# A change to a kernel

A Trainium2 kernel in raw Bass. Each change is traced through the code before it is run; then its result is given, and at the end why.

## The inputs

From the reference program:

~~~python
D_MODEL = 1024
BATCH = 1
SEQ = 512
DEPTH = 2
DEC_BATCH = 8
DEC_SEQ = 8
PAST_LEN = 1024
PAGE_SIZE = 128
N_MIXERS = 2
N_CONV_LAYERS = (DEPTH + 1) // 2
N_NSA_LAYERS = DEPTH // 2
D_CONV = D_MODEL
CONV_W = 31
N_HEADS = 16
N_KV = 4
N_REP = N_HEADS // N_KV
HEAD_DIM = D_MODEL // N_HEADS
ROT_DIM = HEAD_DIM // 4
ROPE_THETA = 500000.0
L_CMP = 32
STRIDE = L_CMP // 2
CMP_HID = 2 * HEAD_DIM
L_SEL = 64
N_TOP = 16
WINDOW = 512
Q_BLOCK = 64
Q_DIM = N_HEADS * HEAD_DIM
KV_DIM = N_KV * HEAD_DIM
GATE_DIM = 3 * N_HEADS
D_IN_NSA = Q_DIM + 6 * KV_DIM + GATE_DIM
D_FF = 4 * D_MODEL
D_PLE = 256
EPS = 1e-6
NEG = -1e30
FORCE = 1e6
kernel_name = 'hybrid_conformer_conv_nsa_decoder_step'
~~~

The reference program's inputs, by name, type and shape:

~~~text
x_prompt: float32 [1, 512, 1024]
x_sample: float32 [8, 8, 1024]
cache_cmp: float32 [1, 80, 128, 2, 4, 64]
cache_sel: float32 [1, 80, 128, 2, 4, 64]
cache_win: float32 [1, 8, 512, 2, 4, 64]
state_conv: float32 [1, 8, 30, 1024]
page_table: int32 [8, 8]
p_prompt: float32 [2, 1, 512, 256]
p_sample: float32 [2, 8, 8, 256]
norm_g: float32 [2, 4, 1024]
w_ff1: float32 [2, 1024, 4096]
w_ff2: float32 [2, 4096, 1024]
w_ple: float32 [2, 256, 1024]
w_ple_gate: float32 [2, 1024, 1024]
b_ple_gate: float32 [2, 1024]
conv_w_pw1: float32 [1, 1024, 2048]
conv_b_pw1: float32 [1, 2048]
conv_w_dw: float32 [1, 31, 1024]
conv_b_dw: float32 [1, 1024]
conv_ln_g: float32 [1, 1024]
conv_ln_b: float32 [1, 1024]
conv_w_pw2: float32 [1, 1024, 1024]
conv_b_pw2: float32 [1, 1024]
nsa_w_in: float32 [1, 1024, 2608]
nsa_w_out: float32 [1, 1024, 1024]
nsa_cmp_pe: float32 [1, 2, 32, 64]
nsa_cmp_w1: float32 [1, 2, 32, 64, 128]
nsa_cmp_w2: float32 [1, 2, 128, 64]
~~~

## The kernel

This version passes the check below. Parts that the changes do not touch are left out, as marked.

~~~python
import numpy as np
import concourse.bass as bass
import concourse.mybir as mybir
from concourse.alu_op_type import AluOpType as ALU
F32 = mybir.dt.float32
F32R = mybir.dt.float32r
I32 = mybir.dt.int32
ACT = mybir.ActivationFunctionType
AX = mybir.AxisListType
P = 128
D = 1024
SEQ = 512
NB = 8
DT = 8
NS = NB * DT
T = SEQ + NS
HT = T // 2
C = D // P
TAPS = 31
PAST = 1024
PAGES = 8
POOL = 80
KV = 4
REP = 4
HD = 64
FF = 4096
FC = FF // P
WIN = 512
EPS = 1e-6
NEG = -1e30
SCALE = HD ** -0.5
WB = 2048
BLK = 4096
Q4 = 4
PT = SEQ // P
TT = PT + 1
EXT_P = SEQ + TAPS - 1
EXT_S = DT + TAPS - 1
EXT = EXT_P + NB * EXT_S
NCP = 32
NCS = 64
def columns(parts):
    at, n = {}, 0
    for name, width in parts:
        at[name] = (n, n + width)
        n += width
    return at, n
PAR, NPAR = columns([("norm_g", 64), ("b_ple", 16), ("b_pw1", 16), ("w_dw", 8 * TAPS), ("b_dw", 8), ("ln_g", 8),
                     ("ln_b", 8), ("b_pw2", 8), ("pe", 2 * 16)])
CON, NCON = columns([("ident", P), ("mean", P), ("pick", 4 * P), ("eps", 1), ("cos", T), ("sin", T), ("causal", P),
                     ("same_q", P), ("cmp_add", PT * NCP), ("cmp_mul", PT * NCP), ("new_add", NB * NS),
                     ("win_add", DT), ("block_no", 16), ("own_kv", 256)])
def mlp_stages(layer):
    return [s for n in range(Q4) for s in ((f"up{layer}{n}", C, "A" * C),
                                           (f"down{layer}{n}", C, ("A" if n == 0 else "D") * C))]
STAGES = ([("pw1", 16, "A" * 16), ("taps", 3, "DAA"), ("pw2", C, "A" * C)] + mlp_stages(0) + [("ple0", C, "A" * C), ("gate0", C, "A" * C),
          ("q", C, "A" * C), ("kv_cmp", 4, "A" * 4), ("k_rot", 4, "A" * 4), ("gates", 1, "A"), ("v_tok", 2 * TT, "A" * 2 * TT),
          ("gates_t", 1, "A"), ("out", C, "A" * C)] + mlp_stages(1)
          + [("ple1", C, "A" * C), ("gate1", C, "A" * C)])
FIRST, FREED = {}, []
_n = {"A": 0, "D": 0}
for _name, _count, _who in STAGES:
    FIRST[_name] = len(FREED)
# ... lines 64 to 66 left out
STAGED = {name: C * n for n, name in enumerate(
    ["conv", "silu", "mlp0", "hid00", "hid01", "hid02", "hid03", "x0", "nsa", "attn",
     "mlp1", "hid10", "hid11", "hid12", "hid13", "x1"])}
INPUT = {"pw1": "conv", "pw2": "silu", "gate0": "x0", "gate1": "x1", "q": "nsa", "kv_cmp": "nsa", "k_rot": "nsa",
         "v_tok": "nsa", "out": "attn"}
for _l in range(2):
    for _q in range(Q4):
        INPUT[f"up{_l}{_q}"] = f"mlp{_l}"
        INPUT[f"down{_l}{_q}"] = f"hid{_l}{_q}"
RAW_OF = {name: C * n for n, name in enumerate(
    ["conv", "mlp0", "hid00", "hid01", "hid02", "hid03", "nsa", "mlp1", "hid10", "hid11", "hid12", "hid13"])}
W_STAGES = ([("pw1", 8), ("pw2", 4)] + [(s, 4) for s, _, _ in mlp_stages(0)] + [("gate0", 4), ("q", 4), ("kv_cmp", 2),
            ("k_rot", 2), ("v_tok", 2), ("out", 4)] + [(s, 4) for s, _, _ in mlp_stages(1)] + [("gate1", 4)])
W_OF, W_END, BLOCKS = {}, [], []
for _s, _c in W_STAGES:
    W_OF[_s] = len(W_END)
    _per = TT if _s == "v_tok" else 2
# ... lines 84 to 94 left out
QT = T // 4
WARM = 4
HALF = 8
SIZE = {"w": WB, "w1": BLK, "ple": WB, "cmp_pages": BLK, "sel_pages": BLK, "win_k": BLK // 4, "win_v": BLK // 4}
B_OF = {b: i for i, b in reversed(list(enumerate(BLOCKS)))}
RAW, SPLIT, RING = 0, 2 * WB, 6 * WB
# ... lines 101 to 113 left out
LAST_THERE, LOADED = [], []
# ... lines 115 to 126 left out
DIRECT = (3, 7)
def adds(n):
    return (C - 1) * sum((a in DIRECT) == (n in DIRECT) for a in range(n))
TAP_TILES = [(C - 3, 19, TAPS), (C - 2, 0, TAPS), (C - 1, 0, TAPS)]
LATE = [C - 3, C - 1]
EARLY = [m for m in range(C) if m not in LATE]
DIAGONALS = [(i, m, j) for i, (m, a, b) in enumerate(TAP_TILES) for j in range(a, b)]
PAIRS = [(c, r, n) for c in range(C) for r in range(2) for n in range(PT)]
PER_C = 2 * PT
def t_group(b, k):
    return 5 * b + k - (b > 0)
def program(nc, ext, out):
    from contextlib import ExitStack
    with ExitStack() as ctx:
        def sb(name, shape, dt=F32):
            return ctx.enter_context(nc.sbuf_tensor(name, shape, dt))
        def sem(name):
            return ctx.enter_context(nc.semaphore(name))
        arena = [16512]
        def at_byte(name, shape, byte, dt=F32):
            return nc.alloc_sbuf_tensor_at(name, shape, dt, offset=byte)
        def sb(name, shape, dt=F32):
            n = 4 * int(np.prod(shape[1:]))
            byte = arena[0]
            arena[0] += (n + 31) // 32 * 32
            return at_byte(name, shape, byte, dt)
# ... lines 153 to 161 left out
        ha = sb("ha", [P, C * T + NS], F32R)
# ... lines 163 to 172 left out
        sq = sb("sq", [P, 4, T])
        sq_sum = sb("sq_sum", [P, T])
# ... lines 175 to 235 left out
        gate_rows = nc.dram_tensor("gate_rows", (NS, 48), F32, kind="Internal").ap()
        ps = ctx.enter_context(nc.psum_tensor("ps", [P, 8, 512], F32))
        STAT = ps[:, 6:8, 0:HT]
        def STAT_Q(n):
            if n in DIRECT:
                return ps[:, 2 * ((FIRST["up00" if n == 3 else "up10"] + 2) % 3), 0:QT]
            return ps[:, 6, HT:HT + QT]
        def split_input(name):
            return (hb, ha) if name == "attn" else (hid_hi, hid_lo) if name.startswith("hid") else (ha, hb)
        def chunk(a, k, lo=0, n=T):
            return a[:, k * T + lo:k * T + lo + n]
        def block_at(i, lo, n):
            return ring[:, PLACE[i][0] + lo:PLACE[i][0] + lo + n]
        def window(b):
            return attn_t[:, 4 * (b % 2):4 * (b % 2) + 4, 0:SEQ]
        def slot(t):
            return ps[:, 2 * (t % 3):2 * (t % 3) + 2, 0:HT]
        def halves(ap):
            return ap.rearrange("p (a t) -> p a t", a=2)
        def sample_rows(m):
            return conv_in[:, m, EXT_P:].rearrange("p (b t) -> p b t", t=EXT_S)
        def pcol(name, i):
            a = PAR[name][0] + i
            return par[:, a:a + 1]
        def tab(name):
            a, b = CON[name]
            return con[:, a:b]
# ... lines 263 to 269 left out
        tile_done = sem("tile_done")
        act_freed = sem("act_freed")
        dve_freed = sem("dve_freed")
        freed = {"A": act_freed, "D": dve_freed}
        sq_ready = sem("sq_ready")
        sq_added = sem("sq_added")
        sq_taken = sem("sq_taken")
        sq_summed = sem("sq_summed")
        y_added = sem("y_added")
        mean_ready = sem("mean_ready")
        std_ready = sem("std_ready")
# ... lines 281 to 283 left out
        w_ready = sem("w_ready")
        raw_ready = sem("raw_ready")
        hi_ready = sem("hi_ready")
        lo_ready = sem("lo_ready")
        wg_hi_ready, wg_ready = sem("wg_hi_ready"), sem("wg_ready")
        silu_done = sem("silu_done")
        pad_zero = sem("pad_zero")
        x_ready = sem("x_ready")
        glu_done = sem("glu_done")
        tap_products = sem("tap_products")
        sample_conv = sem("sample_conv")
        diag_ready = sem("diag_ready")
        diag_used = sem("diag_used")
# ... lines 297 to 334 left out
        def prompt_convolved(engine, m):
            if m < C - 2:
                engine.wait_ge(conv_done, m + 1)
            else:
                engine.wait_ge(act_freed, FREED[FIRST["taps"] + m - (C - 3)][1])
            engine.wait_ge(sample_conv, m + 1)
# ... lines 341 to 428 left out
        def _(pool):
# ... lines 430 to 432 left out
            def sample_products(m):
                pool.wait_ge(glu_done, 2 * m + 2)
                pool.wait_ge(state_in, 16 * C)
                if m > 0:
                    pool.wait_ge(sample_conv, m)
                es = sample_rows(m)
                rows = es[:, :, 0:TAPS]
                windows = bass.AP(tensor=rows.tensor, offset=rows.offset,
                                  ap=[rows.ap[0], rows.ap[1], [1, DT], [1, TAPS]])
                a = PAR["w_dw"][0] + TAPS * m
                taps = par[:, a:a + TAPS].rearrange("p (b t j) -> p b t j", b=1, t=1).to_broadcast((P, NB, DT, TAPS))
                nc.gpsimd.tensor_tensor(tap_prod, windows, taps, ALU.mult).then_inc(tap_products, 1)
            pool.wait_ge(consts_in, 32)
            def split_weights(first, last):
                for j in range(first, last):
                    k = PLACE[B_OF["w", j]][1]
                    pool.wait_ge(w_hi_ready, j + 1)
                    nc.gpsimd.tensor_tensor(w_lo[j % 2][:, :], w_raw[:, k, :], w_hi[j % 2][:, :].bitcast(F32),
                                            ALU.subtract).then_inc(w_ready, 1)
# ... lines 452 to 495 left out
            for i, (c, r, n) in enumerate(PAIRS):
                pool.wait_ge(p_rec, i + 1)
                for e in range(2):
                    rows = p_p[:, i % 4, e, 0:(n + 1) * P]
                    gate = 3 * (2 * c + e) + 1 + r
                    nc.gpsimd.tensor_scalar(rows, rows, rec_p[:, 2 * (i % 4) + e:2 * (i % 4) + e + 1],
                                            gates[:, n, gate:gate + 1], ALU.mult, ALU.mult).then_inc(p_scaled, 1)
            split_weights(W_OF["out"], len(W_END))
        @block.tensor
        def _(pe):
            def slot_free(t):
                if t >= 3:
                    who, n = FREED[t - 3]
                    pe.wait_ge(freed[who], n)
            def block_there(i):
                pe.wait_ge(block_in[PLACE[i][1]], LOADED[i])
            def dense(stage):
                name = INPUT[stage]
                hi, lo = split_input(name)
                def products(m, k, a):
                    j = W_OF[stage] + m // 2
                    at = 2 * P * k + P * (m % 2)
                    wh, wl = w_hi[j % 2][:, at:at + P], w_lo[j % 2][:, at:at + P]
                    to = slot(FIRST[stage] + m)[:, a, :]
                    nc.tensor.matmul(to, wh, chunk(hi, k, a * HT, HT), start=k == 0, stop=False)
                    nc.tensor.matmul(to, wh, chunk(lo, k, a * HT, HT), start=False, stop=False)
                    return nc.tensor.matmul(to, wl, chunk(hi, k, a * HT, HT), start=False, stop=k == C - 1)
                pe.wait_ge(w_ready, W_OF[stage] + 1)
                slot_free(FIRST[stage])
                slot_free(FIRST[stage] + 1)
                for k in range(C):
                    pe.wait_ge(lo_ready, STAGED[name] + k + 1)
                    for m in range(2):
                        for a in range(2):
                            last = products(m, k, a)
                        if k == C - 1:
                            last.then_inc(tile_done, 1)
                for m in range(2, dict((s[0], s[1]) for s in STAGES)[stage]):
                    if m % 2 == 0:
                        pe.wait_ge(w_ready, W_OF[stage] + m // 2 + 1)
                    slot_free(FIRST[stage] + m)
                    for a in range(2):
                        for k in range(C):
                            last = products(m, k, a)
                    last.then_inc(tile_done, 1)
            def ple(layer, norm):
                i = B_OF["ple", layer]
                block_there(i)
                pe.wait_ge(ple_loaded, 16 * (layer + 1))
                w = w_raw[:, PLACE[i][1], :].rearrange("p (k c) -> p k c", k=2)
                for m in range(C):
                    if m == 1:
                        spread(norm)
                    t = FIRST[f"ple{layer}"] + m
                    slot_free(t)
                    for a in range(2):
                        for k in range(2):
                            last = nc.tensor.matmul(slot(t)[:, a, :], w[:, k, m * P:(m + 1) * P],
                                                    ple_in[:, k, a * HT:(a + 1) * HT], start=k == 0, stop=k == 1)
                    last.then_inc(tile_done, 1)
            def mlp(layer):
                for n in range(Q4):
                    dense(f"up{layer}{n}")
                    dense(f"down{layer}{n}")
            def stats(n):
                if n >= 1:
                    pe.wait_ge(std_ready, n)
                if n not in DIRECT:
                    pe.wait_ge(sq_added, adds(n) + C - 1)
                for m in range(C if n in DIRECT else 1):
                    src, end = sq_sum[:, :], 0
                    if n in DIRECT:
                        pe.wait_ge(sq_ready, C * n + m + 1)
                        src, end = sq[:, (C * n + m) % 4, :], C - 1
                    for i in range(4):
                        last = nc.tensor.matmul(STAT_Q(n)[32 * i:32 * i + 32, :], tab("mean")[:, 0:32],
                                                src[:, QT * i:QT * (i + 1)], start=m == 0, stop=m == end)
                    last.then_inc(sq_summed if m == end else sq_taken, 1)
            def spread(n):
                pe.wait_ge(rstd_ready, n + 1)
                for i in range(4):
                    at = QT * (i % 2)
                    last = nc.tensor.matmul(STAT[:, i // 2, at:at + QT], tab("pick")[:, P * i:P * (i + 1)], rstd_q[:, :],
                                            start=True, stop=True)
                last.then_inc(rstd_out, 1)
# ... lines 581 to 585 left out
            for n, (i, m, j) in enumerate(DIAGONALS):
# ... lines 587 to 592 left out
                nc.tensor.matmul(ps[:, 2 * (t % 3), :], diag[:, n % 18, :], conv_in[:, m, j:j + SEQ], start=first,
                                 stop=end).then_inc(tile_done if end else diag_used, 1)
            pe.wait_ge(conv_done, C - 2)
            pe.wait_ge(y_added, len(EARLY) - 1)
# ... lines 597 to 601 left out
                    last = nc.tensor.matmul(STAT[:, a, :], tab("mean"), src[:, a * HT:(a + 1) * HT],
                                            start=i == 0, stop=i == len(LATE))
            last.then_inc(mean_ready, 1)
            stats(1)
            spread(1)
            dense("pw2")
            stats(2)
            spread(2)
            stats(3)
            spread(3)
            mlp(0)
            stats(4)
            ple(0, 4)
            dense("gate0")
            stats(5)
            spread(5)
# ... lines 618 to 769 left out
            def t_slot(n):
                if n >= 2:
                    b, k = [(b, k) for b in range(NB + 1) for k in range(5) if (b, k) != (0, 4)][n - 2]
                    if k == 4:
                        pe.wait_ge(t_fin, b)
                    else:
                        pe.wait_ge(t_out, 4 * b + k + 1)
                return ps[:, 4 + n % 2, :]
            def finish_s(b, n):
                to = t_slot(n)
                pe.wait_ge(acc_ready, b + 1)
                for g in range(2):
                    last = nc.tensor.transpose(to[:, 128 * g:128 * g + 128], acc_s[:, b % 2, 128 * g:128 * g + 128], tab("ident"))
                last.then_inc(t_mm, 1)
# ... lines 784 to 820 left out
            def p_scores(i):
                c, r, n = PAIRS[i]
                if i >= 2:
                    pe.wait_ge(p_exp, i - 1)
                for e in range(2):
                    part = slice(64 * e, 64 * e + 64)
                    last = nc.tensor.matmul(ps[:, 2 * (i % 2) + e, 0:(n + 1) * P], q_rot[part, c, n * P:(n + 1) * P],
                                            k_rot[part, 2 * r + c // 4, 0:(n + 1) * P], start=True, stop=True)
                last.then_inc(p_mm, 1)
            def p_transpose(i):
                n = PAIRS[i][2]
                for e in range(2):
                    pe.wait_ge(p_scaled, 2 * i + e + 1)
                    if i >= 1:
                        pe.wait_ge(pt_out[e], i)
                    for j in range(n + 1):
                        last = nc.tensor.transpose(ps[:, 4 + e, 128 * j:128 * j + 128],
                                                   p_p[:, i % 4, e, 128 * j:128 * j + 128], tab("ident"))
                    last.then_inc(pt_mm[e], 1)
# ... lines 840 to 857 left out
            N = len(PAIRS)
# ... lines 859 to 862 left out
                    p_transpose(i - 3)
                if i >= 4:
                    p_out(i - 4)
            dense("out")
            stats(6)
            spread(6)
            stats(7)
            spread(7)
            mlp(1)
            stats(8)
            ple(1, 8)
            dense("gate1")
        @block.scalar
        def _(act):
            split_done = set()
            def split_weight(j):
                i = B_OF["w", j]
                k = PLACE[i][1]
                if j >= 2:
                    act.wait_ge(tile_done, W_END[j - 2])
                act.wait_ge(block_in[k], LOADED[i])
                nc.scalar.activation(w_hi[j % 2][:, :], w_raw[:, k, :], ACT.Copy).then_inc(w_hi_ready, 1)
                split_done.add(j)
            def tile(stage, m):
                t = FIRST[stage] + m
                per = TT if stage == "v_tok" else 2
                if stage in W_OF and m % per == 0:
                    j = W_OF[stage] + m // per + 1
                    if j != W_OF["out"] and j < len(W_END) and j not in split_done:
                        split_weight(j)
                act.wait_ge(tile_done, t + 1)
                return slot(t)
            def hi_part(name, k, src, src_ready=None):
                hi, _ = split_input(name)
                if src_ready is not None:
                    act.wait_ge(*src_ready)
                nc.scalar.activation(chunk(hi, k), src, ACT.Copy).then_inc(hi_ready, 1)
            def raw(name, k):
                i = STAGED[name] + k
                return sq[:, i % 4, :]
            def norm_hi(name, count, last_reader=None):
                if last_reader is not None:
                    act.wait_ge(tile_done, last_reader)
                for k in range(C):
                    hi_part(name, k, raw(name, k), (raw_ready, count + k + 1))
                    if k == 3 and name in ("mlp0", "mlp1"):
                        split_weight(W_OF["up" + name[3:] + "0"] + 1)
            def square(n, m, src):
                i = C * n + m
                if i >= 4:
                    was_n, was_m = (i - 4) // C, (i - 4) % C
                    if was_n not in DIRECT:
                        act.wait_ge(sq_added, adds(was_n) + max(was_m, 1))
                    elif was_m < C - 1:
                        act.wait_ge(sq_taken, adds(was_n) + was_m + 1)
                    else:
                        act.wait_ge(sq_summed, was_n + 1)
                dst = sq[:, i % 4, :]
                if len(src.shape) == 3:
                    dst = halves(dst)
                nc.scalar.activation(dst, src, ACT.Square).then_inc(sq_ready, 1)
            def std(n):
                act.wait_ge(sq_summed, n + 1)
                nc.scalar.activation(rstd_q[:, :], STAT_Q(n), ACT.Sqrt, bias=tab("eps")).then_inc(std_ready, 1)
            def square_x_chunk(n, update, m):
                act.wait_ge(x_ready, C * update + m + 1)
                square(n, m, x[:, m, :])
            def square_x(n, update):
                for m in range(C):
                    square_x_chunk(n, update, m)
                std(n)
            def to_mix(stage, n, bias=None):
                for m in range(C):
                    p = tile(stage, m)
                    if bias is None:
                        nc.scalar.activation(halves(mix[:, m, :]), p, ACT.Copy).then_inc(act_freed, 1)
                    else:
                        nc.scalar.activation(halves(mix[:, m, :]), p, ACT.Identity, bias=pcol(bias, m)).then_inc(act_freed, 1)
                    act.wait_ge(act_freed, FREED[FIRST[stage] + m][1])
                    square(n, m, mix[:, m, :])
                std(n)
            def mlp(layer, norm):
                for n in range(Q4):
                    name = f"hid{layer}{n}"
                    for m in range(C):
                        p = tile(f"up{layer}{n}", m)
                        i = STAGED[name] + m
                        act.wait_ge(lo_ready, i - 3)
                        nc.scalar.activation(halves(raw(name, m)), p, ACT.Relu).then_inc(act_freed, 1)
                        hi_part(name, m, raw(name, m), (raw_ready, RAW_OF[name] + m + 1))
                    for m in range(C):
                        p = tile(f"down{layer}{n}", m)
                        if n == 0:
                            nc.scalar.activation(halves(mix[:, m, :]), p, ACT.Copy).then_inc(act_freed, 1)
                        if n == Q4 - 1:
                            act.wait_ge(dve_freed, FREED[FIRST[f"down{layer}{n}"] + m][1])
                            square(norm, m, mix[:, m, :])
                std(norm)
            def x_hi(name, update):
                for k in range(C):
                    hi_part(name, k, x[:, k, :], (x_ready, C * update + k + 1))
            def ple(layer):
                for m in range(C):
                    p = tile(f"ple{layer}", m)
                    nc.scalar.activation(halves(emb[:, m, :]), p, ACT.Copy).then_inc(act_freed, 1)
            def gate(layer, norm=None):
                for m in range(C):
                    if m >= 1 and norm is not None:
                        square_x_chunk(norm, 2, m - 1)
                    p = tile(f"gate{layer}", m)
                    nc.scalar.activation(halves(mix[:, m, :]), p, ACT.Sigmoid,
                                         bias=pcol("b_ple", C * layer + m)).then_inc(act_freed, 1)
# ... lines 975 to 983 left out
            def diagonals(first, last):
                for n in range(first, last):
                    i, m, j = DIAGONALS[n]
                    if n >= 18:
                        was, _, tap = DIAGONALS[n - 18]
                        act.wait_ge(diag_used, n - 17 - sum(d[2] == TAPS - 1 for d in DIAGONALS[:n - 17]))
                        if tap == TAPS - 1:
                            act.wait_ge(tile_done, FIRST["taps"] + was + 1)
                    nc.scalar.activation(diag[:, n % 18, :], tab("ident"), ACT.Copy,
                                         scale=pcol("w_dw", TAPS * m + j)).then_inc(diag_ready, 1)
# ... lines 994 to 1006 left out
            for i in range(2):
                t = FIRST["taps"] + 1 + i
                act.wait_ge(tile_done, t + 1)
                nc.scalar.activation(y[:, C - 2 + i, 0:SEQ], ps[:, 2 * (t % 3), :], ACT.Identity,
                                     bias=pcol("b_dw", C - 2 + i)).then_inc(act_freed, 1)
            for m in range(C):
                act.wait_ge(centred, m + 1)
                square(1, m, y[:, m, :])
            std(1)
            for m in range(C):
                act.wait_ge(normed, m + 1)
                i = STAGED["silu"] + m
                act.wait_ge(lo_ready, i - 3)
                nc.scalar.activation(raw("silu", m), y[:, m, :], ACT.Silu, scale=pcol("ln_g", m),
                                     bias=pcol("ln_b", m)).then_inc(silu_done, 1)
                hi_part("silu", m, raw("silu", m), (silu_done, m + 1))
                if m == 3:
                    split_weight(W_OF["pw2"] + 1)
            to_mix("pw2", 2, "b_pw2")
            square_x(3, 0)
            norm_hi("mlp0", RAW_OF["mlp0"], FIRST["up00"])
            mlp(0, 4)
            ple(0)
            x_hi("x0", 1)
            gate(0, 5)
            square_x_chunk(5, 2, C - 1)
            std(5)
            norm_hi("nsa", RAW_OF["nsa"], FIRST["ple0"])
            for stage, dst in (("q", q), ("kv_cmp", kv_cmp), ("k_rot", k_rot)):
                for m in range(C if stage == "q" else 4):
                    p = tile(stage, m)
                    scale = SCALE if stage == "q" else 1.0
                    if stage != "kv_cmp":
                        partners = q_rot[:, m, :] if stage == "q" else sq[:, m, :]
                        if stage == "k_rot" and m == 0:
                            act.wait_ge(lo_ready, STAGED["nsa"] + C)
                        nc.scalar.activation(halves(partners), p, ACT.Copy, scale=scale)
                    nc.scalar.activation(halves(dst[:, m, :]), p, ACT.Copy, scale=scale).then_inc(act_freed, 1)
                if stage != "kv_cmp":
                    act.wait_ge(act_freed, FREED[FIRST[stage] + (C if stage == "q" else 4) - 1][1])
# ... lines 1047 to 1089 left out
            def hid_silu(u):
                act.wait_ge(hid_ab, u + 1)
                nc.scalar.activation(hid_s[:, u % 2, :], hid_s[:, u % 2, :], ACT.Silu).then_inc(hid_ready, 1)
# ... lines 1093 to 1099 left out
            def probs_transposed(n):
                act.wait_ge(w2_mm, 2 * NB)
                act.wait_ge(ct_mm, n + 2)
                nc.scalar.activation(pc_t[:, :, n * P:(n + 1) * P], ps[:, 4 + n % 2, :].rearrange("p (j t) -> p j t", j=4),
                                     ACT.Copy).then_inc(ct_out, 1)
# ... lines 1105 to 1115 left out
            def window_out(b):
                act.wait_ge(s_mm, b + 1)
                if b >= 2:
                    act.wait_ge(t_mm, t_group(b - 2, 3) + 1)
                nc.scalar.activation(p_s[:, b % 2, 1088:1600], ps[:, 2, :], ACT.Copy).then_inc(s_win, 1)
# ... lines 1121 to 1138 left out
            def p_exps(i):
                n = PAIRS[i][2]
                act.wait_ge(p_max, i + 1)
                if i >= 4:
                    act.wait_ge(pt_mm[0], i - 3)
                    act.wait_ge(pt_mm[1], i - 3)
                for e in range(2):
                    col = 2 * (i % 4) + e
                    last = nc.scalar.activation(p_p[:, i % 4, e, 0:(n + 1) * P], ps[:, 2 * (i % 2) + e, 0:(n + 1) * P], ACT.Exp,
                                                bias=nmax_p[:, col:col + 1], accum_out=sum_p[:, col:col + 1])
                last.then_inc(p_exp, 1)
            def p_move(i):
                n = PAIRS[i][2]
                act.wait_ge(pt_mm[0], i + 1)
                if i >= 2:
                    act.wait_ge(po_mm, i - 1)
                nc.scalar.activation(pt_p[:, i % 2, 0, 0:(n + 1) * P], ps[:, 4, 0:(n + 1) * P], ACT.Copy).then_inc(pt_out[0], 1)
            def rows_out(c):
                if c == 0:
                    act.wait_ge(win_stored[0], 16 * (NB // 2))
                    act.wait_ge(win_stored[1], 16 * (NB // 2))
                act.wait_ge(po_mm, PER_C * (c + 1))
                nc.scalar.activation(attn_t[:, c, 0:SEQ], ps[:, 6 + c % 2, :], ACT.Copy).then_inc(ot_out, 1)
            act.wait_ge(t_mm, 5 * NB)
            N = len(PAIRS)
# ... lines 1164 to 1172 left out
                    split_weight(W_OF["out"] + (i - 32) // 8)
            rows_out(C - 1)
            act.wait_ge(ot_out, C)
            for m in range(C):
                hi_part("attn", m, attn_t[:, m, :], (t_fin, NB))
            to_mix("out", 6)
            square_x(7, 3)
            norm_hi("mlp1", RAW_OF["mlp1"], FIRST["up10"])
            mlp(1, 8)
            ple(1)
            x_hi("x1", 4)
            gate(1)
        @block.vector
        def _(dve):
            steps = [0]
            def step(ins):
                steps[0] += 1
                ins.then_inc(dve_step, 1)
                return steps[0]
            def after(n):
                dve.wait_ge(dve_step, n)
            def get_rstd(n):
                dve.wait_ge(std_ready, n + 1)
                nc.vector.reciprocal(rstd_q[:, :], rstd_q[:, :]).then_inc(rstd_ready, 1)
                dve.wait_ge(rstd_out, n + 1)
            def lo_part(name, k, src):
                hi, lo = split_input(name)
                dve.wait_ge(hi_ready, STAGED[name] + k + 1)
                nc.vector.tensor_tensor(chunk(lo, k), src, chunk(hi, k).bitcast(F32), ALU.subtract).then_inc(lo_ready, 1)
            def raw(name, k):
                return sq[:, (STAGED[name] + k) % 4, :]
            def add_square(n, m):
                if m == 0:
                    return
                dve.wait_ge(sq_ready, C * n + m + 1)
                if m > 1:
                    dve.wait_ge(sq_added, adds(n) + m - 1)
                so_far = sq[:, C * n % 4, :] if m == 1 else sq_sum[:, :]
                nc.vector.tensor_tensor(sq_sum[:, :], so_far, sq[:, (C * n + m) % 4, :], ALU.add).then_inc(sq_added, 1)
            def pre_norm(n, g, name):
                get_rstd(n)
                for m in range(C + 1):
                    if m < C:
                        nc.vector.scalar_tensor_tensor(halves(raw(name, m)), halves(x[:, m, :]),
                                                       pcol("norm_g", C * g + m), STAT, ALU.mult, ALU.mult).then_inc(raw_ready, 1)
                    if m >= 1:
                        lo_part(name, m - 1, raw(name, m - 1))
            def mlp(layer, norm):
                for n in range(Q4):
                    name = f"hid{layer}{n}"
                    for m in range(C):
                        dve.wait_ge(act_freed, FREED[FIRST[f"up{layer}{n}"] + m][1])
                        r = raw(name, m)
                        nc.vector.tensor_tensor(r, r, r, ALU.mult).then_inc(raw_ready, 1)
                        lo_part(name, m, r)
                    for m in range(C if n else 0):
                        if n == Q4 - 1 and m >= 1:
                            add_square(norm, m - 1)
                        t = FIRST[f"down{layer}{n}"] + m
                        dve.wait_ge(tile_done, t + 1)
                        dve.wait_ge(act_freed, FREED[FIRST[f"down{layer}0"] + m][1])
                        if n >= 2:
                            dve.wait_ge(dve_freed, FREED[FIRST[f"down{layer}{n - 1}"] + m][1])
                        nc.vector.tensor_tensor(halves(mix[:, m, :]), slot(t), halves(mix[:, m, :]),
                                                ALU.add).then_inc(dve_freed, 1)
                add_square(norm, C - 1)
            def post_norm(n, g):
                get_rstd(n)
                done = []
                for m in range(C + 1):
                    if m < C:
                        done.append(step(nc.vector.scalar_tensor_tensor(
                            halves(mix[:, m, :]), halves(mix[:, m, :]), pcol("norm_g", C * g + m), STAT,
                            ALU.mult, ALU.mult)))
                    if m >= 1:
                        after(done[m - 1])
                        nc.vector.tensor_tensor(x[:, m - 1, :], x[:, m - 1, :], mix[:, m - 1, :],
                                                ALU.add).then_inc(x_ready, 1)
            def ple(layer, norm=None):
                for m in range(C):
                    dve.wait_ge(act_freed, FREED[FIRST[f"gate{layer}"] + m][1])
                    after(step(nc.vector.tensor_tensor(mix[:, m, :], mix[:, m, :], emb[:, m, :], ALU.mult)))
                    nc.vector.tensor_tensor(x[:, m, :], x[:, m, :], mix[:, m, :], ALU.add).then_inc(x_ready, 1)
                    if norm is not None and m >= 1:
                        add_square(norm, m - 1)
                if norm is not None:
                    add_square(norm, C - 1)
# ... lines 1260 to 1266 left out
            def conv_samples(m):
                dve.wait_ge(tap_products, m + 1)
                ys = y[:, m, SEQ:].rearrange("p (b t) -> p b t", t=DT)
                after(step(nc.vector.tensor_reduce(ys, tap_prod, AX.X, ALU.add)))
                nc.vector.tensor_scalar(ys, ys, pcol("b_dw", m), None, ALU.add).then_inc(sample_conv, 1)
# ... lines 1272 to 1304 left out
            for m in range(C + 2):
                if m < C:
                    nc.vector.tensor_tensor(halves(y[:, m, :]), halves(y[:, m, :]), STAT, ALU.subtract).then_inc(centred, 1)
                if m >= 2:
                    add_square(1, m - 2)
            get_rstd(1)
            for m in range(C + 2):
                if m < C:
                    nc.vector.tensor_tensor(halves(y[:, m, :]), halves(y[:, m, :]), STAT, ALU.mult).then_inc(normed, 1)
                if m >= 2:
                    dve.wait_ge(silu_done, m - 1)
                    lo_part("silu", m - 2, raw("silu", m - 2))
            for m in range(C):
                add_square(2, m)
            post_norm(2, 1)
            pre_norm(3, 2, "mlp0")
            mlp(0, 4)
            post_norm(4, 3)
            for m in range(C):
                lo_part("x0", m, x[:, m, :])
            ple(0, 5)
            pre_norm(5, 4, "nsa")
# ... lines 1327 to 1339 left out
            def chain(ins):
                after(step(ins))
# ... lines 1342 to 1354 left out
            def block_queries(src):
                for g in range(2):
                    for e in range(2):
                        part = slice(64 * e, 64 * e + 64)
                        last = nc.vector.tensor_copy(
                            qbd[part, :, g, e, :].rearrange("p b (r i) -> p b r i", r=REP),
                            src[part, 4 * g:4 * g + 4, SEQ:T].rearrange("p r (b i) -> p b r i", b=NB))
                last.then_inc(qbd_ready, 1)
            dve.wait_ge(qbd_zero, 1)
            block_queries(q)
            def groups(n):
                k, w, at = (NB, NCS, 0) if n == 0 else (16, NCP, 8 + 16 * (n - 1))
                pr = pc[n - 1] if n else pc_s
                return (pr.rearrange("p (k w) -> p k w", k=k), cmax[:, at:at + k].rearrange("p (k o) -> p k o", o=1),
                        csum[:, at:at + k].rearrange("p (k o) -> p k o", o=1), (P, k, w))
# ... lines 1370 to 1453 left out
            def heads_out(b, n):
                dve.wait_ge(t_mm, n + 1)
                for g in range(2):
                    lo = 128 * g + 64 * g
                    src = ps[:, 4 + n % 2, lo:lo + 64].rearrange("p (e r i) -> p r i e", e=2, r=REP)
                    last = nc.vector.tensor_reduce(
                        attn_t[:, 4 * g:4 * g + 4, SEQ + DT * b:SEQ + DT * b + DT].rearrange("p r (i o) -> p r i o", o=1),
                        src, AX.X, ALU.add)
                last.then_inc(t_fin, 1)
# ... lines 1463 to 1470 left out
            def p_top(i):
                n = PAIRS[i][2]
                dve.wait_ge(p_mm, i + 1)
                if i >= 4:
                    dve.wait_ge(p_exp, i - 3)
                lo, col = 2 * (i % 2), 2 * (i % 4)
                s = ps[:, lo:lo + 2, n * P:(n + 1) * P]
                chain(nc.vector.tensor_tensor(s, s, tab("causal").rearrange("p (o k) -> p o k", o=1).to_broadcast((P, 2, P)),
                                              ALU.add))
                nc.vector.tensor_reduce(nmax_p[:, col:col + 2].rearrange("p (e o) -> p e o", o=1), ps[:, lo:lo + 2, 0:(n + 1) * P],
                                        AX.X, ALU.max, negate=True).then_inc(p_max, 1)
            def p_sums(i):
                col = 2 * (i % 4)
                dve.wait_ge(p_exp, i + 1)
                if i >= 4:
                    dve.wait_ge(p_scaled, 2 * (i - 3))
                nc.vector.reciprocal(rec_p[:, col:col + 2], sum_p[:, col:col + 2]).then_inc(p_rec, 1)
            def p_move(i):
                n = PAIRS[i][2]
                dve.wait_ge(pt_mm[1], i + 1)
                if i >= 2:
                    dve.wait_ge(po_mm, i - 1)
                nc.vector.tensor_copy(pt_p[:, i % 2, 1, 0:(n + 1) * P], ps[:, 5, 0:(n + 1) * P]).then_inc(pt_out[1], 1)
            N = len(PAIRS)
# ... lines 1495 to 1499 left out
                if i >= 3:
                    p_move(i - 3)
            for m in range(C):
                lo_part("attn", m, attn_t[:, m, :])
            for m in range(C):
                add_square(6, m)
            post_norm(6, 5)
            pre_norm(7, 6, "mlp1")
            mlp(1, 8)
            post_norm(8, 7)
            for m in range(C):
                lo_part("x1", m, x[:, m, :])
            ple(1)
def feature_major(a):
    a = np.asarray(a)
    r = a.reshape(a.shape[:-1] + (a.shape[-1] // P, P))
    n = a.ndim - 2
    return np.ascontiguousarray(np.moveaxis(r, [n, n + 1, n + 2], [n + 2, n + 1, n]))
def weight_blocks(w, width=256):
    k, m = w.shape
    return w.reshape(k // P, P, m // width, width).transpose(2, 1, 0, 3).reshape(m // width, P, -1)
def mlp_blocks(up, down):
    f = FF // Q4
    return [weight_blocks(part) for n in range(Q4) for part in (up[:, f * n:f * n + f], down[f * n:f * n + f])]
HEAD_ORDER = np.arange(D).reshape(2, 2, REP, HD).transpose(0, 2, 1, 3).reshape(-1)
def constants():
    t = np.zeros((P, NCON), np.float32)
    def put(name, v):
        a, b = CON[name]
        t[:v.shape[0], a:b] = v.reshape(v.shape[0], -1)
# ... lines 1530 to 1539 left out
    pos = np.concatenate([np.arange(SEQ), np.tile(PAST + np.arange(DT), NB)]).astype(np.float32)
# ... lines 1541 to 1559 left out
    put("block_no", np.tile(np.arange(16), (P, 1)))
    put("own_kv", (np.arange(256) // HD)[None, :] == g[:, None])
    return t
def kernel(**inputs):
# ... lines 1564 to 1569 left out
    def put(name, a):
        lo, hi = PAR[name]
        par[:, lo:hi] = a.reshape(-1, P).T
# ... lines 1573 to 1576 left out
    lo, hi = PAR["w_dw"]
# ... lines 1578 to 1582 left out
    lo, hi = PAR["pe"]
# ... lines 1584 to 1617 left out
    ext = {k[3:]: nc.dram_tensor(k, a.shape, mybir.dt.from_np(a.dtype), kind="ExternalInput").ap()
           for k, a in arrays.items()}
    out = {k: nc.dram_tensor(f"out_{k}", s, F32, kind="ExternalOutput").ap() for k, s in outs.items()}
# ... lines 1621 to 1623 left out
    def kv_rows(a, i):
        return a[:, 2 * i:2 * i + 2].transpose(2, 1, 0).reshape(T, KV, HD)
# ... lines 1626 to 1642 left out
~~~

## The check

Each version is built for the chip and then run in the instruction-level simulator with its race detector on. The run must end, and the outputs must be finite and agree with the reference within bounds. A version can fail by a data race, a semaphore race, a deadlock, NaN or inf, wrong values, a read of memory that it has not written, or a refusal by the build. The simulator fills memory that was never written with NaN and refuses most reads of bytes that still belong to an earlier tile.

## Change 1, to the kernel above

~~~diff
--- before.py
+++ after.py
@@ -51,7 +51,7 @@
                      ("same_q", P), ("cmp_add", PT * NCP), ("cmp_mul", PT * NCP), ("new_add", NB * NS),
                      ("win_add", DT), ("block_no", 16), ("own_kv", 256)])
 def mlp_stages(layer):
-    return [s for n in range(Q4) for s in ((f"up{layer}{n}", C, "A" * C),
+    return [s for n in range(Q4) for s in ((f"up{layer}{n}", C, "D" * C),
                                            (f"down{layer}{n}", C, ("A" if n == 0 else "D") * C))]
 STAGES = ([("pw1", 16, "A" * 16), ("taps", 3, "DAA"), ("pw2", C, "A" * C)] + mlp_stages(0) + [("ple0", C, "A" * C), ("gate0", C, "A" * C),
           ("q", C, "A" * C), ("kv_cmp", 4, "A" * 4), ("k_rot", 4, "A" * 4), ("gates", 1, "A"), ("v_tok", 2 * TT, "A" * 2 * TT),
@@ -74,7 +74,7 @@
         INPUT[f"up{_l}{_q}"] = f"mlp{_l}"
         INPUT[f"down{_l}{_q}"] = f"hid{_l}{_q}"
 RAW_OF = {name: C * n for n, name in enumerate(
-    ["conv", "mlp0", "hid00", "hid01", "hid02", "hid03", "nsa", "mlp1", "hid10", "hid11", "hid12", "hid13"])}
+    ["conv", "hid00", "hid01", "hid02", "hid03", "nsa", "hid10", "hid11", "hid12", "hid13"])}
 W_STAGES = ([("pw1", 8), ("pw2", 4)] + [(s, 4) for s, _, _ in mlp_stages(0)] + [("gate0", 4), ("q", 4), ("kv_cmp", 2),
             ("k_rot", 2), ("v_tok", 2), ("out", 4)] + [(s, 4) for s, _, _ in mlp_stages(1)] + [("gate1", 4)])
 W_OF, W_END, BLOCKS = {}, [], []
@@ -287,6 +287,8 @@
         lo_ready = sem("lo_ready")
         wg_hi_ready, wg_ready = sem("wg_hi_ready"), sem("wg_ready")
         silu_done = sem("silu_done")
+        hid_squared = sem("hid_squared")
+        scale_ready = sem("scale_ready")
         pad_zero = sem("pad_zero")
         x_ready = sem("x_ready")
         glu_done = sem("glu_done")
@@ -509,7 +511,7 @@
                     pe.wait_ge(freed[who], n)
             def block_there(i):
                 pe.wait_ge(block_in[PLACE[i][1]], LOADED[i])
-            def dense(stage):
+            def dense(stage, norm=None):
                 name = INPUT[stage]
                 hi, lo = split_input(name)
                 def products(m, k, a):
@@ -530,6 +532,10 @@
                             last = products(m, k, a)
                         if k == C - 1:
                             last.then_inc(tile_done, 1)
+                    if norm is not None:
+                        stats_chunk(norm, k)
+                if norm is not None:
+                    pe.wait_ge(std_ready, norm + 1)
                 for m in range(2, dict((s[0], s[1]) for s in STAGES)[stage]):
                     if m % 2 == 0:
                         pe.wait_ge(w_ready, W_OF[stage] + m // 2 + 1)
@@ -537,6 +543,8 @@
                     for a in range(2):
                         for k in range(C):
                             last = products(m, k, a)
+                        if norm is not None and (m, a) == (2, 0):
+                            spread(norm)
                     last.then_inc(tile_done, 1)
             def ple(layer, norm):
                 i = B_OF["ple", layer]
@@ -555,22 +563,24 @@
                     last.then_inc(tile_done, 1)
             def mlp(layer):
                 for n in range(Q4):
-                    dense(f"up{layer}{n}")
+                    dense(f"up{layer}{n}", DIRECT[layer] if n == 0 else None)
                     dense(f"down{layer}{n}")
             def stats(n):
                 if n >= 1:
                     pe.wait_ge(std_ready, n)
-                if n not in DIRECT:
-                    pe.wait_ge(sq_added, adds(n) + C - 1)
-                for m in range(C if n in DIRECT else 1):
-                    src, end = sq_sum[:, :], 0
-                    if n in DIRECT:
-                        pe.wait_ge(sq_ready, C * n + m + 1)
-                        src, end = sq[:, (C * n + m) % 4, :], C - 1
-                    for i in range(4):
-                        last = nc.tensor.matmul(STAT_Q(n)[32 * i:32 * i + 32, :], tab("mean")[:, 0:32],
-                                                src[:, QT * i:QT * (i + 1)], start=m == 0, stop=m == end)
-                    last.then_inc(sq_summed if m == end else sq_taken, 1)
+                pe.wait_ge(sq_added, adds(n) + C - 1)
+                for i in range(4):
+                    last = nc.tensor.matmul(STAT_Q(n)[32 * i:32 * i + 32, :], tab("mean")[:, 0:32],
+                                            sq_sum[:, QT * i:QT * (i + 1)], start=True, stop=True)
+                last.then_inc(sq_summed, 1)
+            def stats_chunk(n, m):
+                if m == 0:
+                    pe.wait_ge(std_ready, n)
+                pe.wait_ge(sq_ready, C * n + m + 1)
+                for i in range(4):
+                    last = nc.tensor.matmul(STAT_Q(n)[32 * i:32 * i + 32, :], tab("mean")[:, 0:32],
+                                            sq[:, (C * n + m) % 4, QT * i:QT * (i + 1)], start=m == 0, stop=m == C - 1)
+                last.then_inc(sq_summed if m == C - 1 else sq_taken, 1)
             def spread(n):
                 pe.wait_ge(rstd_ready, n + 1)
                 for i in range(4):
@@ -607,8 +617,6 @@
             dense("pw2")
             stats(2)
             spread(2)
-            stats(3)
-            spread(3)
             mlp(0)
             stats(4)
             ple(0, 4)
@@ -866,8 +874,6 @@
             dense("out")
             stats(6)
             spread(6)
-            stats(7)
-            spread(7)
             mlp(1)
             stats(8)
             ple(1, 8)
@@ -905,8 +911,15 @@
                     act.wait_ge(tile_done, last_reader)
                 for k in range(C):
                     hi_part(name, k, raw(name, k), (raw_ready, count + k + 1))
-                    if k == 3 and name in ("mlp0", "mlp1"):
-                        split_weight(W_OF["up" + name[3:] + "0"] + 1)
+            def mlp_in(layer, n, update):
+                split_weight(W_OF[f"up{layer}0"] + 1)
+                act.wait_ge(tile_done, FIRST[f"up{layer}0"])
+                for k in range(C):
+                    act.wait_ge(x_ready, C * update + k + 1)
+                    nc.scalar.activation(chunk(ha, k), x[:, k, :], ACT.Copy,
+                                         scale=pcol("norm_g", C * (2 + 4 * layer) + k)).then_inc(hi_ready, 1)
+                    square(n, k, x[:, k, :])
+                std(n)
             def square(n, m, src):
                 i = C * n + m
                 if i >= 4:
@@ -927,10 +940,6 @@
             def square_x_chunk(n, update, m):
                 act.wait_ge(x_ready, C * update + m + 1)
                 square(n, m, x[:, m, :])
-            def square_x(n, update):
-                for m in range(C):
-                    square_x_chunk(n, update, m)
-                std(n)
             def to_mix(stage, n, bias=None):
                 for m in range(C):
                     p = tile(stage, m)
@@ -945,11 +954,11 @@
                 for n in range(Q4):
                     name = f"hid{layer}{n}"
                     for m in range(C):
-                        p = tile(f"up{layer}{n}", m)
-                        i = STAGED[name] + m
-                        act.wait_ge(lo_ready, i - 3)
-                        nc.scalar.activation(halves(raw(name, m)), p, ACT.Relu).then_inc(act_freed, 1)
-                        hi_part(name, m, raw(name, m), (raw_ready, RAW_OF[name] + m + 1))
+                        tile(f"up{layer}{n}", m)
+                        i = RAW_OF[name] + m - C * (1 + layer)
+                        act.wait_ge(raw_ready, RAW_OF[name] + m + 1)
+                        nc.scalar.activation(raw(name, m), raw(name, m), ACT.Square).then_inc(hid_squared, 1)
+                        hi_part(name, m, raw(name, m), (hid_squared, i + 1))
                     for m in range(C):
                         p = tile(f"down{layer}{n}", m)
                         if n == 0:
@@ -1023,8 +1032,7 @@
                 if m == 3:
                     split_weight(W_OF["pw2"] + 1)
             to_mix("pw2", 2, "b_pw2")
-            square_x(3, 0)
-            norm_hi("mlp0", RAW_OF["mlp0"], FIRST["up00"])
+            mlp_in(0, 3, 0)
             mlp(0, 4)
             ple(0)
             x_hi("x0", 1)
@@ -1176,8 +1184,7 @@
             for m in range(C):
                 hi_part("attn", m, attn_t[:, m, :], (t_fin, NB))
             to_mix("out", 6)
-            square_x(7, 3)
-            norm_hi("mlp1", RAW_OF["mlp1"], FIRST["up10"])
+            mlp_in(1, 7, 3)
             mlp(1, 8)
             ple(1)
             x_hi("x1", 4)
@@ -1218,12 +1225,17 @@
                     if m >= 1:
                         lo_part(name, m - 1, raw(name, m - 1))
             def mlp(layer, norm):
+                get_rstd(DIRECT[layer])
+                nc.vector.tensor_copy(halves(sq_sum[:, :]), STAT).then_inc(scale_ready, 1)
+                dve.wait_ge(scale_ready, layer + 1)
                 for n in range(Q4):
                     name = f"hid{layer}{n}"
                     for m in range(C):
-                        dve.wait_ge(act_freed, FREED[FIRST[f"up{layer}{n}"] + m][1])
+                        t = FIRST[f"up{layer}{n}"] + m
+                        dve.wait_ge(tile_done, t + 1)
                         r = raw(name, m)
-                        nc.vector.tensor_tensor(r, r, r, ALU.mult).then_inc(raw_ready, 1)
+                        nc.vector.scalar_tensor_tensor(halves(r), slot(t), 0.0, halves(sq_sum[:, :]), ALU.max,
+                                                       ALU.mult).then_inc(dve_freed, 1)
                         lo_part(name, m, r)
                     for m in range(C if n else 0):
                         if n == Q4 - 1 and m >= 1:
@@ -1236,18 +1248,24 @@
                         nc.vector.tensor_tensor(halves(mix[:, m, :]), slot(t), halves(mix[:, m, :]),
                                                 ALU.add).then_inc(dve_freed, 1)
                 add_square(norm, C - 1)
-            def post_norm(n, g):
+            def post_norm(n, g, name=None):
                 get_rstd(n)
                 done = []
-                for m in range(C + 1):
+                for m in range(C + 2):
                     if m < C:
                         done.append(step(nc.vector.scalar_tensor_tensor(
                             halves(mix[:, m, :]), halves(mix[:, m, :]), pcol("norm_g", C * g + m), STAT,
                             ALU.mult, ALU.mult)))
-                    if m >= 1:
+                    if 1 <= m <= C:
                         after(done[m - 1])
                         nc.vector.tensor_tensor(x[:, m - 1, :], x[:, m - 1, :], mix[:, m - 1, :],
                                                 ALU.add).then_inc(x_ready, 1)
+                    if m >= 2 and name is not None:
+                        hi, lo = split_input(name)
+                        dve.wait_ge(hi_ready, STAGED[name] + m - 1)
+                        nc.vector.scalar_tensor_tensor(chunk(lo, m - 2), x[:, m - 2, :], pcol("norm_g", C * (g + 1) + m - 2),
+                                                       chunk(hi, m - 2).bitcast(F32), ALU.mult,
+                                                       ALU.subtract).then_inc(lo_ready, 1)
             def ple(layer, norm=None):
                 for m in range(C):
                     dve.wait_ge(act_freed, FREED[FIRST[f"gate{layer}"] + m][1])
@@ -1316,8 +1334,7 @@
                     lo_part("silu", m - 2, raw("silu", m - 2))
             for m in range(C):
                 add_square(2, m)
-            post_norm(2, 1)
-            pre_norm(3, 2, "mlp0")
+            post_norm(2, 1, "mlp0")
             mlp(0, 4)
             post_norm(4, 3)
             for m in range(C):
@@ -1503,8 +1520,7 @@
                 lo_part("attn", m, attn_t[:, m, :])
             for m in range(C):
                 add_square(6, m)
-            post_norm(6, 5)
-            pre_norm(7, 6, "mlp1")
+            post_norm(6, 5, "mlp1")
             mlp(1, 8)
             post_norm(8, 7)
             for m in range(C):
~~~

### Trace

1. The diff, hunk by hunk.
 - `mlp_stages`: the up tiles become "D", so they are counted on `dve_freed`.
 - `RAW_OF`: `mlp0` and `mlp1` go; `hid00` becomes 8, `hid01` 16, `nsa` 40.
 - New semaphores `hid_squared` and `scale_ready`.
 - PE `dense` gets `norm`: `stats_chunk` after each k, a wait on `std_ready`, `spread` after (2, 0). It touches slot banks, the STAT banks 6 and 7, and `sq`.
 - PE `mlp` passes `DIRECT[layer]`; `stats` keeps only the summed form; calls of `stats(3)`, `spread(3)`, `stats(7)`, `spread(7)` go.
 - ACT: `norm_hi` loses its split, `mlp_in` appears, `square_x` goes. `mlp` squares `sq` slots in place, waiting on `raw_ready` and `hid_squared`.
 - DVE `mlp`: `get_rstd`, a copy of STAT to `sq_sum`, then `scalar_tensor_tensor` from PSUM with `dve_freed`.
 - DVE `post_norm` takes `name` and writes the low part of the scaled x; two `pre_norm` calls go.

2. Operand legality. `nc.vector.scalar_tensor_tensor(halves(r), slot(t), 0.0, halves(sq_sum[:, :]), ALU.max, ALU.mult)` has one tensor input in PSUM and one in SBUF. The Trainium skill's PSUM page allows at most one tensor input from PSUM on VectorE, so this is within the rule. `tensor_copy(halves(sq_sum[:, :]), STAT)` also has one PSUM input. In `mlp_in`, `ACT.Copy` with a [P, 1] scale into `ha` (F32R) combines forms used in `diagonals` and `hi_part`. No refusal follows.

3. Does `mlp_in(0, 3, 0)` start without a cycle? `split_weight(W_OF["up00"] + 1)` waits `tile_done` at the end of the last-but-one pw2 block, which PE reaches. Block W_OF["up00"] itself is split by `tile("pw2", 6)`. ACT waits `tile_done, FIRST["up00"]`, meaning pw2 is complete, before overwriting `ha`. For k = 0 it waits x_ready 1, which DVE supplies at m = 1 of `post_norm`. DVE at m = 2 waits `hi_ready, STAGED["mlp0"] + 1`, exactly the increment just made. At m = 9 it waits for +8, the last one. This handshake advances.

4. `square(3, k, ...)` has i = 24 + k. For k = 0..3, was_n = 2 and the wait is `sq_added` at adds(2) + max(4 + k, 1). adds(2) is 14, so it is 18 to 21 out of the 21 that norm 2 brings. For k = 4, was_n = 3, was_m = 0, adds(3) = 0, so it waits `sq_taken` 1. PE gives that in `stats_chunk(3, 0)`, which needs `lo_ready` for k = 0, sq_ready 25 and std_ready 3. None of those depends on k = 4. At k = 7 the wait is sq_taken 4 from chunk 3. PE's last chunk increments `sq_summed` to 4, and `std(3)` proceeds.

5. Can the statistics collide with the products? STAT_Q(3) is in bank 2*((FIRST["up00"] + 2) % 3), the third slot, while m = 0, 1 use the other two. Its previous tile is pw2 m = 7, whose ACT read precedes the chain of mix, square, norm 2 and x_ready feeding k = 0. After the k loop, `pe.wait_ge(std_ready, norm + 1)` waits for 4, after ACT has read STAT_Q. Only then does m = 2 write that slot. That bank is ordered.

6. `spread(3)` follows (2, 0) and waits rstd_ready 4. DVE reaches `get_rstd(3)` after `post_norm`, sees std_ready 4, and increments rstd_ready. The earlier STAT reads in `post_norm` were covered by `after(done[7])`. The copy then fills `sq_sum`, whose last PE reader, `stats(2)`, is long complete by `sq_summed` 3. `scale_ready` reaches 1 and DVE waits for `layer + 1` = 1.

7. First trip of the hidden loop, n = 0, m = 0. DVE waits `tile_done` for FIRST["up00"] and writes `r = raw("hid00", 0)`, `sq` slot 24 % 4 = 0. The last PE read of that slot was chunk 4, ordered by std_ready. The instruction carries only `.then_inc(dve_freed, 1)`. The removed line carried `.then_inc(raw_ready, 1)`.

8. ACT on the same trip runs `act.wait_ge(raw_ready, RAW_OF[name] + m + 1)`, so 8 + 0 + 1 = 9. Who increments `raw_ready`? The printed increment is in `pre_norm`, 8 per call. The conv norm supplies 8: the passing version put `mlp0` at base 8 for that reason, so the unprinted DVE lines bring no more than this by then. The `pre_norm` for mlp0 is deleted in this diff. The next is `pre_norm(5, 4, "nsa")`, which sits after `mlp(0, 4)` and `post_norm` on the DVE queue. So the value remains 8 and the wait needs 9.

9. Does anything let ACT past? DVE goes on to `lo_part("hid00", 0, r)`, which waits `hi_ready, STAGED["hid00"] + 1`. That increment is the `hi_part` after ACT's square, which is after the blocked wait. So DVE is blocked on ACT and ACT on a `raw_ready` increment that lies behind DVE's own block. PE gets at most one freed up tile: m = 3 passes on the tile 0 free, and m = 4 needs the tile 1 free, which DVE never gives. Pool and DMA instructions do not increment `raw_ready` in any printed line. The cycle is closed on every schedule.

10. Remaining places, briefly. `norm_hi("nsa", RAW_OF["nsa"], ...)` would wait 41 to 48, which assumes 32 hidden increments of `raw_ready`; those are exactly the missing ones, so the constant confirms the mismatch rather than curing it. `hid_squared` counting i = 0..31 in layer 0 and 32.. in layer 1 is consistent: 8 - 8 = 0 and 48 - 16 = 32. The in-place square followed by `hid_squared` is a proper same-engine wait. `square(4, ...)` and later norms are not reached.

11. Weighing. No earlier race, refusal or unwritten read was found along the path through the conv part, pw2, post-norm and the merged statistics. The first fault met is the wait for `raw_ready` 9 with only 8 increments available before it, certain on any ordering. The forecast is a deadlock in the first hidden tile of layer 0's MLP.

Verdict before the run: it deadlocks (chance of passing: 3 in 100).

### Result

The version deadlocked.

~~~text
DeadlockException: Deadlock detected!
simulate(): machine quiescent with 31 timeline(s) still parked — deadlock:
  core 0 I-147: parked on SemWait { wait: SyncWait { sync_type: semaphore, id: 132, ant_name: Some("w_ready"), wait_mode: sem_ge_imm, wait_value: Some(15), wait_reg: None }, receive_overhead_ns: 0 }
  core 0 I-15768: parked on SemWait { wait: SyncWait { sync_type: semaphore, id: 133, ant_name: Some("raw_ready"), wait_mode: sem_ge_imm, wait_value: Some(9), wait_reg: None }, receive_overhead_ns: 8 }
  core 0 I-18131: parked on SemWait { wait: SyncWait { sync_type: semaphore, id: 134, ant_name: Some("hi_ready"), wait_mode: sem_ge_imm, wait_value: Some(25), wait_reg: None }, receive_overhead_ns: 7 }
[cut]
~~~

## Trying a fix

Steps 7 to 9 found this fault: I-15768 is parked on `raw_ready` 9, I-18131 on `hi_ready` 25, and I-147 on `w_ready` 15. ACT can wait on the producer's `dve_freed`; step 10's `nsa` base must then become 8.

~~~diff
--- before.py
+++ after.py
@@ -75,5 +75,5 @@
         INPUT[f"down{_l}{_q}"] = f"hid{_l}{_q}"
 RAW_OF = {name: C * n for n, name in enumerate(
-    ["conv", "hid00", "hid01", "hid02", "hid03", "nsa", "hid10", "hid11", "hid12", "hid13"])}
+    ["conv", "nsa"])}
 W_STAGES = ([("pw1", 8), ("pw2", 4)] + [(s, 4) for s, _, _ in mlp_stages(0)] + [("gate0", 4), ("q", 4), ("kv_cmp", 2),
             ("k_rot", 2), ("v_tok", 2), ("out", 4)] + [(s, 4) for s, _, _ in mlp_stages(1)] + [("gate1", 4)])
@@ -956,6 +956,6 @@
                     for m in range(C):
                         tile(f"up{layer}{n}", m)
-                        i = RAW_OF[name] + m - C * (1 + layer)
-                        act.wait_ge(raw_ready, RAW_OF[name] + m + 1)
+                        i = C * (Q4 * layer + n) + m
+                        act.wait_ge(dve_freed, FREED[FIRST[f"up{layer}{n}"] + m][1])
                         nc.scalar.activation(raw(name, m), raw(name, m), ACT.Square).then_inc(hid_squared, 1)
                         hi_part(name, m, raw(name, m), (hid_squared, i + 1))
~~~

`FREED` gives the count reached by the very instruction that writes the `sq` slot, so ACT can square it and raise `hi_ready` for DVE. `hid_squared` still counts 1 to 64. With only `pre_norm` raising `raw_ready`, `nsa` waits 9 to 16. The risks are a left-out line that uses a removed `RAW_OF` key and a later race that the deadlock hid; the printed slot and bank handshakes show none, so a pass is likely. Chance of passing: 83 in 100.

The patched version passed the check.

The run confirms that nothing else in the program fails this check; the patched version was not run on a chip. The patch cures the fault: ACT's square is ordered after the write of `r` by that write's own increment, and no order beyond that is added. Nothing of the change is given up. "With only `pre_norm` raising `raw_ready`" rests on left-out lines for `conv`. What `FREED` holds rests on left-out lines 64 to 66; its use in `slot_free` and the pass fit the count named. The `RAW_OF` hunk was not tested alone.

## Why change 1 failed

A wait needs its whole count from increments that are not queued behind the waiter's own dependants; the rule comes from the code. Before the change, the DVE line `tensor_tensor(r, r, r, ALU.mult)` raised the very semaphore that ACT awaited. The Trainium skill's page on debugging hangs names unsatisfiable semaphore waits as a cause, so a chip would hang too (not run).

The trace in hindsight. The forecast was right, by the real cause; steps 7 to 9 decided it. Step 3 is false where `split_weight(W_OF["up00"] + 1)` is said to wait for "the last-but-one pw2 block": `W_END[j - 2]` is index `W_OF["up00"]` - 1, the last pw2 block. Nothing hangs on it. Step 9 holds; PE at m = 4 meets the wait on `w_ready` (12 + 2 + 1) before `slot_free`; block 14 is split only in `tile("up00", 2)`. The eight `conv` increments rested on left-out lines; the message and the pass, with `nsa` based at 8, fit them. Step 10's second wait, 41 for `nsa`, is 9 in the patched version.

To carry over. When a change replaces a producing instruction and its `then_inc`, list every wait on the old semaphore, on every engine, and recount both the increments left and the base constants such as `RAW_OF`.
